# A change to a kernel

A Trainium2 kernel in raw Bass. Each change is traced through the code before it is run; then its result is given, and at the end why.

## The inputs

From the reference program:

~~~python
D_MODEL = 1024
BATCH = 1
SEQ = 256
DEPTH = 2
GDN_HEADS = 4
GDN_DK = 128
GDN_DV = 128
CONV_WIDTH = 4
GDN_CHUNK = 64
ATT_HEADS = 4
ATT_DH = 128
IDX_HEADS = 4
IDX_DH = 64
TOPK_MAX = 256
Q_BLOCK = 128
GLA_HEADS = 4
GLA_DK = D_MODEL // 2 // GLA_HEADS
GLA_DV = D_MODEL // GLA_HEADS
GLA_RANK = 16
GLA_TAU = 16.0
GLA_CHUNK = 64
N_GROUPS = 4
EXPERTS_PER_GROUP = 8
N_EXPERTS = N_GROUPS * EXPERTS_PER_GROUP
TOP_K_EXPERTS = 2
D_EXPERT = 512
MOE_BLOCK = 128
ROPE_THETA = 10000.0
EPS = 1e-6
GDN_QK = GDN_HEADS * GDN_DK
GDN_V = GDN_HEADS * GDN_DV
ATT_W = ATT_HEADS * ATT_DH
EVEN_SPLITS = [GDN_QK, GDN_QK, GDN_V, GDN_V, GDN_HEADS, GDN_HEADS,
               ATT_W, ATT_W, ATT_W, IDX_HEADS * IDX_DH, IDX_DH, IDX_HEADS]
EVEN_IN = int(sum(EVEN_SPLITS))
EVEN_MIX = GDN_V + ATT_W
ODD_SPLITS = [GLA_HEADS * GLA_DK, GLA_HEADS * GLA_DK, GLA_HEADS * GLA_DV,
              GLA_HEADS * GLA_DV, GLA_RANK]
ODD_IN = int(sum(ODD_SPLITS))
ODD_MIX = GLA_HEADS * GLA_DV
def setup_inputs(seed=0):
    out = dict(first_inputs(seed))
    for name, value in second_inputs(seed + 1).items():
        if name != "x":
            out[name + "_2"] = value
    return out
def setup_inputs(seed=0):
    import zlib
    import numpy as np
    out = dict(_drawn_inputs(seed))
    spreads = {}
    factors = {'norm_mix': 2.814,
     'gdn_dt_bias': 8.0,
     'gdn_out_norm': 6.363,
     'gla_b_gate2': 3.718,
     'gla_out_norm': 8.0,
     'router_group_b': 8.0,
     'router_exp_b': 5.638,
     'b_gate_2': 8.0,
     'b_forget_2': 64.0,
     'mla_q_norm_2': 8.0,
     'mla_kv_norm_2': 8.0,
     'conv_b_2': 5.904,
     'conv_ln_g_2': 7.117,
     'conv_ln_b_2': 8.0,
     'b_router_group_2': 8.0,
     'b_router_expert_2': 7.271}
    for name, (base, spread) in spreads.items():
        noise = np.random.default_rng([zlib.crc32(name.encode()), seed]).standard_normal(out[name].shape)
        drawn = base * np.exp(spread * noise) if base else spread * noise
        out[name] = jnp.asarray(drawn.astype(out[name].dtype))
    for name, factor in factors.items():
        out[name] = (out[name] * factor).astype(out[name].dtype)
    return out
~~~

## The kernel

This version passes the check below. Parts that the changes do not touch are left out, as marked.

~~~python
from contextlib import ExitStack
import concourse.bass as bass
import concourse.mybir as mybir
import numpy as np
ALU = mybir.AluOpType
ACT = mybir.ActivationFunctionType
F32 = mybir.dt.float32
I32 = mybir.dt.int32
U32 = mybir.dt.uint32
AX = mybir.AxisListType
P = 128
D = 1024
KD = D // P
S = 256
NT = S // P
H = 4
CH = 64
NCH = S // CH
# ... lines 19 to 23 left out
NR = 6
SLOT = 4096
# ... lines 26 to 30 left out
QA, KA, VA, ZA, BA, QB, KB, VB, QI, KI, WI = 0, 512, 1024, 1536, 2048, 2056, 2568, 3080, 3592, 3848, 3912
MIX2 = dict(cq=0, ckv=256, kr=384, sbq=416, sbv=928, conv=1184, fxq=1696, fxv=2208, ff=2464, gate=2468)
def constant_columns():
# ... lines 34 to 39 left out
    def rotation(half, heads, width, first=0):
        r = np.zeros((P, P))
        for h in range(heads):
            for j in range(half):
                a, b = first + h * width + j, first + h * width + half + j
# ... lines 45 to 56 left out
    c = {
# ... lines 58 to 68 left out
        "blk16": ((i[:, None] // 16) == (i[None, :] // 16)) * 1.0,
        "off16": ((i[:, None] // 16) != (i[None, :] // 16)) * 1.0,
# ... lines 71 to 76 stand in the diff
        "slots": np.broadcast_to(np.arange(1, CAP + 1), (P, CAP)),
        "iota": np.broadcast_to(np.arange(E), (P, E)),
        "inv": inv,
        "small": np.broadcast_to(np.array([1e-6, 1e-5, 1.0, np.log(128.0 ** -0.5), 0.0]), (P, 5)),
# ... lines 81 to 84 left out
def rows(v):
    return np.broadcast_to(np.asarray(v).reshape(1, -1), (P, np.asarray(v).size))
# ... lines 87 to 91 left out
def parameter_columns(a):
    c = {"c": cols(a["c"][0]), "final": cols(a["final_norm"])}
    for l in range(2):
        c[f"ada_b{l}"] = cols(a["ada_b"][l])
        c[f"norm_mix{l}"] = cols(a["norm_mix"][l])
        c[f"norm_ffn{l}"] = cols(a["norm_ffn"][l])
        c[f"rw{l}"] = router_columns(a["router_group_w"][l], a["router_exp_w"][l].transpose(1, 0, 2).reshape(D, E))
# ... lines 99 to 117 left out
class Engine:
# ... lines 119 to 124 left out
    def skip(self, name, n=1):
        base, k = self.seen.setdefault(name, (0, 0))
        self.seen[name] = (base, k + n)
    def due(self, name, n=1):
        if self.loops:
            assert name in self.loops[-1][0] or n == 0, f"{name} in a loop"
        self.skip(name, n)
        return self.value(name)
    def enter(self, i, per, start=0):
        saved = {}
        for name, k in per.items():
# ... lines 136 to 138 left out
        self.loops.append((per, saved))
    def leave(self, passes):
        per, saved = self.loops.pop()
        for name, k in per.items():
            assert self.seen[name][1] == k, (name, self.seen[name][1], k)
            base, n = saved[name]
# ... lines 145 to 151 stand in the diff
gates_ready gate_pre cums_ready cums_read decay_pre decay_ready qk_ready qkn_ready
mats_ready scales_ready tri_ready tri_read kv_ready kv_read
# ... lines 154 to 161 left out
stored
""".split()
# ... lines 164 to 170 stand in the diff
        for m in range(4):
            for n in ("step", "column", "row", "loaded", "up", "silu", "hid", "used"):
                sems[f"over_{n}{m}"] = ctx.enter_context(nc.semaphore(f"over_{n}{m}"))
        for s in range(NR):
            sems[f"slot{s}"] = ctx.enter_context(nc.semaphore(f"slot{s}"))
        def view(at, *dims):
            n = int(np.prod(dims))
            assert 0 <= at and at + n <= slab_words, (at, dims, slab_words)
            v = slab[:, at:at + n]
            if len(dims) == 2:
                v = v.rearrange("p (a b) -> p a b", a=dims[0])
            if len(dims) == 3:
                v = v.rearrange("p (a b c) -> p a b c", a=dims[0], b=dims[1])
            return v
        ring = view(0, NR, SLOT)
        VEC = NR * SLOT
        vec = view(VEC, vec_w)
        XO = VEC + vec_w
# ... lines 189 to 192 left out
        AO = HO + KD * S + 2 * S
        AEND = slab_words
        def v(name, *dims):
            at, n = vec_at[name]
            return view(VEC + at, *(dims or (n,)))
# ... lines 198 to 209 left out
        def over(ap, *dims):
            return ap.unsqueeze(1).broadcast_to([ap.shape[0], *dims, ap.shape[-1]])
        def along(ap, n):
            return ap.unsqueeze(len(ap.shape)).broadcast_to([*ap.shape, n])
        mm = nc.tensor.matmul
        V, A, G = nc.vector, nc.scalar, nc.gpsimd
# ... lines 216 to 218 left out
        def sl(s, k, at=0, n=None):
            w = SLOT // k
            return ring[:, s, :].rearrange("p (k n) -> p k n", k=k)[:, :, at:at + (n or w)]
        def fill_cols(w, c0, n, extra=()):
            def f(s):
                r = [(sl(s, KD, 0, n), kxn(w, c0, n))]
                at = n
                for c, m in extra:
                    r.append((sl(s, KD, at, m), kxn(w, c, m)))
                    at += m
                return r
            return f
        def ada_fills(l):
            return [fill_cols(a["ada_w"][l], 512 * j, 512) for j in range(12)]
# ... lines 233 to 241 stand in the diff
        def moe1_fills(l, i):
            def up(w, e):
                return lambda s: [(sl(s, KD), a[w][l, e].rearrange("(k p) n -> p k n", p=P))]
            def down(e):
                return lambda s: [(sl(s, 4), a["exp_w2"][l, e].rearrange("(k p) n -> p k n", p=P))]
            return [up(w, 2 * i + j) for w in ("exp_w1", "exp_w3") for j in range(2)] + [down(2 * i + j) for j in range(2)]
        def moe2_fills(l, i):
            def gate_up(e):
                def f(s):
                    return [(sl(s, KD, 256 * j, 256), a[w][l, e].rearrange("(k p) n -> p k n", p=P))
                            for j, w in enumerate(("w_exp_gate_2", "w_exp_up_2"))]
                return f
            def down(e):
                def f(s):
                    return [(sl(s, 4)[:, 2 * j:2 * j + 2, :],
# ... lines 257 to 259 left out
        def mix2_fills(l):
# ... lines 261 to 265 left out
            def gate(dc):
                def f(s):
                    return [(sl(s, KD)[:, :, 128 * n:128 * n + 128], kxn(w, MIX2["gate"] + n * D + dc * P, P))
                            for n in range(4)]
                return f
            def branch(j):
                def f(s):
                    return [(sl(s, 4)[:, 2 * i:2 * i + 2, :],
                             a["w_branch_2"][l, 2 * j + i].rearrange("(k p) n -> p k n", p=P)) for i in range(2)]
                return f
            return [fill_cols(w, 0, 416, ((MIX2["ff"], 4),)), fill_cols(w, MIX2["sbq"], 512),
                    fill_cols(w, MIX2["sbv"], 256, ((MIX2["fxv"], 256),)), fill_cols(w, MIX2["conv"], 512),
# ... lines 278 to 285 stand in the diff
        MOE2_FREE = [1, 1, 2, 3, 3, 4]
        UNITS = {1: 3, 2: 4}
        PASSES = {1: E // 2, 2: E // 4}
# ... lines 289 to 291 left out
        def _(sp):
            sp.dma_start(xT, a["xT"].rearrange("(k p) n -> p k n", p=P)).then_inc(sems["inputs_in"], 16)
            at = [0, 0, [None] * NR]
            def fill(f, free):
                s = at[0] % NR
                if at[2][s] is not None:
                    sp.wait_ge(sems["unit_done"], at[2][s])
                for dst, src in f(s):
                    sp.dma_start(dst, src).then_inc(sems[f"slot{s}"], 16)
                at[2][s] = free
                at[0] += 1
            def phase(fills, free, units):
                for f, u in zip(fills, free):
                    fill(f, at[1] + u)
                at[1] += units
            def experts(l, kind, pass_fills, free):
                first, units, passes = at[1], UNITS[kind], PASSES[kind]
                for f, u in zip(pass_fills(l, 0), free):
                    fill(f, first + u)
                with sp.Fori(1, passes) as i:
                    for j, f in enumerate(pass_fills(l, i)):
                        s = (at[0] + j) % NR
                        sp.wait_ge(sems["unit_done"], (i - 1) * units + (first + free[j]))
                        for dst, src in f(s):
                            sp.dma_start(dst, src).then_inc(sems[f"slot{s}"], 16)
                at[1] = first + passes * units
# ... lines 318 to 325 stand in the diff
                experts(l, 1, moe1_fills, MOE1_FREE)
            for l in range(2):
                phase(mix2_fills(l), MIX2_FREE, MIX2_UNITS)
                experts(l, 2, moe2_fills, MOE2_FREE)
            sp.wait_ge(sems["x_ready"], 7)
            sp.dma_start(out.rearrange("(k p) n -> p k n", p=P), xT).then_inc(sems["stored"], 16)
            sp.wait_ge(sems["stored"], 16)
        PER = AO
        modc = view(PER, 48)
# ... lines 335 to 342 stand in the diff
            q.e.wait_ge(sems[f"slot{s}"], q.due(f"slot{s}", 16 * dmas))
            return s
        def accumulate(out_ap, pairs):
            for n, (lhs, rhs) in enumerate(pairs):
                ins = mm(out_ap, lhs, rhs, start=(n == 0), stop=(n == len(pairs) - 1), skip_group_check=True)
            return ins
        class Units:
            def __init__(self, q):
                self.q, self.n = q, 0
            def bank(self):
                if self.n >= 4:
                    q = self.q
                    q.e.wait_ge(sems["lin_read"], q.due("lin_read"))
                self.n += 1
                return (self.n - 1) % 4
            def end(self):
                q = self.q
                q.e.wait_ge(sems["lin_read"], q.due("lin_read", min(4, self.n)))
        def pe_features(u, s, src, c0, n=2, k=KD):
            b = u.bank()
            for j in range(n):
                ins = accumulate(psum[:, b, S * j:S * j + S],
                                 [(sl(s, k)[:, i, c0 + P * j:c0 + P * j + P], src[:, i, :]) for i in range(k)])
            ins.then_inc(sems["unit_done"], 1)
        def pe_tokens(u, s, src, c0, n, tile, k=KD):
            b = u.bank()
            accumulate(psum[:, b, 0:n], [(src[:, i, P * tile:P * tile + P], sl(s, k)[:, i, c0:c0 + n])
                                         for i in range(k)]).then_inc(sems["unit_done"], 1)
        def act_unit(q, b, dst, func=ACT.Copy, n=512, shape=None, **kw):
            q.e.wait_ge(sems["unit_done"], q.due("unit_done"))
# ... lines 373 to 375 left out
            return A.activation(dst, src, func, **kw).then_inc(sems["lin_read"], 1)
        def pe_square_sum(q, sq, chunks=KD, dst=None, n=S):
            q.e.wait_ge(sems["sq_ready"], q.due("sq_ready"))
            accumulate(banks(7, 1, n) if dst is None else dst,
# ... lines 380 to 386 left out
        def act_norm(q):
            A.activation(NSQ, xT, ACT.Square).then_inc(sems["sq_ready"], 1)
            act_rstd(q, rstd[:, 0, :], banks(7, 1, S), D, EPS6).then_inc(sems["rstd_ready"], 1)
        def dve_norm(q, gain, shift, dst):
            q.e.wait_ge(sems["rstd_ready"], q.due("rstd_ready"))
            V.tensor_tensor(dst, xT, over(rstd[:, 0, :], KD), ALU.mult).then_inc(sems["dve_step"], 1)
            q.e.wait_ge(sems["dve_step"], q.due("dve_step"))
            for k in range(KD):
                if shift is None:
                    ins = V.tensor_scalar(dst[:, k, :], dst[:, k, :], gain[:, k:k + 1], None, ALU.mult)
                else:
# ... lines 398 to 415 stand in the diff
                                   op0=ALU.add, op1=ALU.mult).then_inc(sems["dve_step"], 1)
            q.e.wait_ge(sems["dve_step"], q.due("dve_step"))
        def pe_out(q, src):
            u = Units(q)
            for j in range(2):
                s = slot(q)
                for n in range(2):
                    pe_features(u, s, src, 2 * P * n)
            q.skip("lin_read", 3)
        def dve_residual(q, gate0):
            for b in range(4):
                q.e.wait_ge(sems["unit_done"], q.due("unit_done"))
                for j in range(2):
                    k = 2 * b + j
                    ins = V.scalar_tensor_tensor(out=xT[:, k, :], in0=psum[:, b, S * j:S * j + S],
                                                 scalar=modc[:, gate0 + k:gate0 + k + 1], in1=xT[:, k, :],
                                                 op0=ALU.mult, op1=ALU.add)
                if b < 3:
                    ins.then_inc(sems["lin_read"], 1)
            q.skip("lin_read", 3)
            return ins
        class Attention:
# ... lines 438 to 452 left out
                                       op0=ALU.mult, op1=op).then_inc(sems["dve_step"], 1)
                q.e.wait_ge(sems["dve_step"], q.due("dve_step"))
# ... lines 455 to 463 left out
                V.reciprocal(self.sums[:, t, :], self.sums[:, t, :]).then_inc(sems["dve_step"], 1)
                q.e.wait_ge(sems["dve_step"], q.due("dve_step"))
# ... lines 466 to 475 left out
            def act_turned(self, q):
                q.e.wait_ge(sems["turned"], q.due("turned"))
                A.activation(self.pT, banks(4, 3, H, 3, P), ACT.Copy).then_inc(sems["turned_read"], 1)
            def pe_values(self, q, v_of, out_of):
                q.e.wait_ge(sems["turned_read"], q.due("turned_read"))
                for j in range(H):
                    h = self.order[j]
                    o = out_of(h)
                    mm(o, v_of(h, 0), self.pT[:, j, 0:2, :].rearrange("p a b -> p (a b)"), start=True, stop=False,
                       skip_group_check=True)
                    ins = mm(o[:, P:S], v_of(h, 1), self.pT[:, j, 2, :], start=False, stop=True, skip_group_check=True)
# ... lines 487 to 491 left out
        PI = 3.1415925
        pre = view(A0, 12, S + 3)
# ... lines 494 to 499 stand in the diff
        qi, ki = view(R0 + 3072, 2, S), view(R0 + 3584, S)
        cosA, sinA, cosI, sinI = (view(R0 + 3840 + S * j, S) for j in range(4))
# ... lines 502 to 508 left out
            V.tensor_copy(tab_f, tab_pos).then_inc(sems["dve_step"], 1)
            q.e.wait_ge(sems["dve_step"], q.due("dve_step"))
            for j, pos in ((0, 0), (1, 0), (2, 1)):
                V.tensor_scalar(tab_r, tab_f[:, pos, :], inv[:, j:j + 1], None, ALU.mult).then_inc(sems["dve_step"], 1)
                q.e.wait_ge(sems["dve_step"], q.due("dve_step"))
                V.tensor_scalar(tab_k, tab_r, 1.0 / TWO_PI, ROUND, ALU.mult, ALU.add).then_inc(sems["dve_step"], 1)
                q.e.wait_ge(sems["dve_step"], q.due("dve_step"))
                V.tensor_scalar(tab_k, tab_k, ROUND, None, ALU.subtract).then_inc(sems["dve_step"], 1)
                q.e.wait_ge(sems["dve_step"], q.due("dve_step"))
                V.scalar_tensor_tensor(out=tab_r, in0=tab_k, scalar=-C1, in1=tab_r, op0=ALU.mult, op1=ALU.add).then_inc(sems["dve_step"], 1)
                q.e.wait_ge(sems["dve_step"], q.due("dve_step"))
                V.scalar_tensor_tensor(out=tab_r, in0=tab_k, scalar=-C2, in1=tab_r, op0=ALU.mult, op1=ALU.add).then_inc(sems["dve_step"], 1)
                q.e.wait_ge(sems["dve_step"], q.due("dve_step"))
                V.tensor_scalar(tab_arg[:, j, 0, :], tab_r, PI, -PI, ALU.min, ALU.max)
                V.tensor_scalar(tab_r, tab_r, np.pi / 2, None, ALU.add).then_inc(sems["dve_step"], 1)
                q.e.wait_ge(sems["dve_step"], q.due("dve_step"))
                V.tensor_scalar(tab_k, tab_r, PI, -TWO_PI, ALU.is_gt, ALU.mult).then_inc(sems["dve_step"], 1)
                q.e.wait_ge(sems["dve_step"], q.due("dve_step"))
                V.tensor_tensor(tab_r, tab_r, tab_k, ALU.add).then_inc(sems["dve_step"], 1)
                q.e.wait_ge(sems["dve_step"], q.due("dve_step"))
                ins = V.tensor_scalar(tab_arg[:, j, 1, :], tab_r, PI, -PI, ALU.min, ALU.max)
                if j < 2:
                    ins.then_inc(sems["dve_step"], 1)
                    q.e.wait_ge(sems["dve_step"], q.due("dve_step"))
# ... lines 533 to 539 left out
        def pe_even_in(q):
            u = Units(q)
            q.e.wait_ge(sems["norm_ready"], q.due("norm_ready"))
            for j in range(3):
                s = slot(q)
# ... lines 545 to 552 left out
            ins.then_inc(sems["unit_done"], 1)
# ... lines 554 to 557 left out
            ins.then_inc(sems["unit_done"], 1)
# ... lines 559 to 590 left out
        def dve_conv(q):
            q.e.wait_ge(sems["lin_read"], q.due("lin_read", 6))
# ... lines 593 to 602 left out
                    ins.then_inc(sems["dve_step"], 1)
                    q.e.wait_ge(sems["dve_step"], q.due("dve_step"))
# ... lines 605 to 618 left out
        def dve_rope(q):
            q.e.wait_ge(sems["lin_read"], q.due("lin_read", 11))
# ... lines 621 to 625 left out
                V.tensor_tensor(x, x, over(c, n), ALU.mult).then_inc(sems["dve_step"], 1)
                q.e.wait_ge(sems["dve_step"], q.due("dve_step"))
                ins = V.tensor_tensor(x, x, t1[:, 0:n, :], ALU.add)
                if n > 1:
                    ins.then_inc(sems["dve_step"], 1)
                    q.e.wait_ge(sems["dve_step"], q.due("dve_step"))
# ... lines 632 to 640 left out
        def act_relu(q):
            for t in range(NT):
# ... lines 643 to 645 left out
                A.activation(relu, banks(4 + 2 * t, 2, H, S), ACT.Relu, scale=1.0).then_inc(sems["relu_ready"], 1)
        def dve_keep(q, t):
            q.e.wait_ge(sems["relu_ready"], q.due("relu_ready"))
# ... lines 649 to 651 left out
                    V.tensor_scalar(score, relu[:, n, :], w, None, ALU.mult).then_inc(sems["dve_step"], 1)
                    q.e.wait_ge(sems["dve_step"], q.due("dve_step"))
                else:
                    V.scalar_tensor_tensor(out=score, in0=relu[:, n, :], scalar=w, in1=score,
                                           op0=ALU.mult, op1=ALU.add).then_inc(sems["dve_step"], 1)
                    q.e.wait_ge(sems["dve_step"], q.due("dve_step"))
# ... lines 658 to 663 left out
                V.max(best, work).then_inc(sems["dve_step"], 1)
                q.e.wait_ge(sems["dve_step"], q.due("dve_step"))
                V.match_replace(work, best, work, TAKEN).then_inc(sems["dve_step"], 1)
                q.e.wait_ge(sems["dve_step"], q.due("dve_step"))
            V.tensor_scalar(keep[:, t, :], work, (NEG + TAKEN) / 2, OFF, ALU.is_gt, ALU.mult).then_inc(sems["dve_step"], 1)
            q.e.wait_ge(sems["dve_step"], q.due("dve_step"))
            return V.tensor_tensor(keep[:, t, :], keep[:, t, :], causal, ALU.add)
# ... lines 671 to 680 stand in the diff
            q.e.wait_ge(sems["attn_ready"], q.due("attn_ready"))
            A.activation(mix[:, 4:8, :], banks(0, 2, H, S), ACT.Copy).then_inc(sems["attn_read"], 1)
        def dve_sparse(q):
            for t in range(NT):
                dve_keep(q, t).then_inc(sems["dve_step"], 1)
                q.e.wait_ge(sems["dve_step"], q.due("dve_step"))
# ... lines 687 to 730 left out
            q.e.wait_ge(sems["dve_step"], q.due("dve_step"))
            V.scalar_tensor_tensor(out=g2, in0=g1, scalar=-1.0, in1=g1, op0=ALU.mult, op1=ALU.max).then_inc(sems["dve_step"], 1)
            q.e.wait_ge(sems["dve_step"], q.due("dve_step"))
# ... lines 734 to 743 left out
            V.tensor_tensor(g1, g1, g3, ALU.add).then_inc(sems["dve_step"], 1)
            q.e.wait_ge(sems["dve_step"], q.due("dve_step"))
# ... lines 746 to 762 left out
            V.tensor_copy(cN, psum[:, 6, 0:TH]).then_inc(sems["dve_step"], 1)
            q.e.wait_ge(sems["dve_step"], q.due("dve_step"))
# ... lines 765 to 874 left out
        def dve_inverse(q):
# ... lines 876 to 880 left out
            V.tensor_tensor(Lt, b02, blk, ALU.mult).then_inc(sems["dve_step"], 1)
            q.e.wait_ge(sems["dve_step"], q.due("dve_step"))
# ... lines 883 to 902 left out
            V.tensor_tensor(kv, kv, wide, ALU.subtract).then_inc(sems["tri_read"], 1)
            q.e.wait_ge(sems["tri_ready"], q.due("tri_ready"))
# ... lines 905 to 917 stand in the diff
                ins.then_inc(sems["dstate_ready"], 1)
                for h in range(H):
                    o = banks(4, 2, H, S)[:, h, CH * c:CH * c + CH]
                    mm(o, Sst[:, h, :], cv[:, h, CH * c:CH * c + CH], start=True, stop=False, skip_group_check=True)
# ... lines 922 to 929 stand in the diff
            q.e.wait_ge(sems["state_ready"], q.due("state_ready"))
            for c in range(NCH):
# ... lines 932 to 936 left out
                if c < NCH - 1:
# ... lines 938 to 944 left out
            q.skip("dstate_ready")
            q.skip("scan_out")
            q.skip("state_ready", NCH - 1)
        def act_delta_out(q):
            q.e.wait_ge(sems["scan_out"], q.due("scan_out", NCH))
# ... lines 950 to 961 left out
            V.tensor_tensor(mix[:, 0:H, :], banks(4, 2, H, S), nsq[:, H:, :], ALU.mult).then_inc(sems["dve_step"], 1)
            q.e.wait_ge(sems["dve_step"], q.due("dve_step"))
# ... lines 964 to 978 left out
        def act_even(q):
# ... lines 980 to 982 left out
            act_delta_norm(q)
            act_delta_norm2(q)
# ... lines 985 to 994 stand in the diff
            q.e.wait_ge(sems["attn_read"], q.due("attn_read"))
            dve_gates(q)
# ... lines 997 to 1003 left out
            dve_residual(q, 16).then_inc(sems["x_ready"], 1)
            q.e.wait_ge(sems["x_ready"], q.due("x_ready"))
        gq, gk = view(A0, H, S), view(A0 + 1024, H, S)
        gv = view(A0 + 2048, NT, D)
# ... lines 1008 to 1015 left out
        ebl = view(A0 + 17664, H * NCH)
        gsq = hT
        def pe_gla_in(q):
            u = Units(q)
            q.e.wait_ge(sems["norm_ready"], q.due("norm_ready"))
            s = slot(q)
            accumulate(psum[0:16, 5, 0:S], [(sl(s, KD)[:, k, 0:16], hT[:, k, :]) for k in range(KD)])\
                .then_inc(sems["unit_done"], 1)
            for j in range(2):
                s = slot(q)
                for n in range(2):
                    pe_features(u, s, hT, 2 * P * n)
                if j == 0:
                    q.e.wait_ge(sems["glr_ready"], q.due("glr_ready"))
# ... lines 1030 to 1032 left out
            for j in range(2):
                s = slot(q)
                for t in range(NT):
                    pe_tokens(u, s, hT, 0, 512, t)
            for j in range(2):
                s = slot(q)
# ... lines 1039 to 1041 left out
        def act_gla_in(q):
            q.e.wait_ge(sems["unit_done"], q.due("unit_done"))
            A.activation(glr[0:16, :], psum[0:16, 5, 0:S], ACT.Copy).then_inc(sems["glr_ready"], 1)
# ... lines 1045 to 1056 left out
        def dve_gla_gates(q):
# ... lines 1058 to 1061 left out
            ins.then_inc(sems["dve_step"], 1)
            q.e.wait_ge(sems["dve_step"], q.due("dve_step"))
            V.scalar_tensor_tensor(out=eq, in0=la, scalar=-1.0, in1=la, op0=ALU.mult, op1=ALU.max).then_inc(sems["gexp_pre"], 1)
            q.e.wait_ge(sems["gexp_ready"], q.due("gexp_ready"))
            V.scalar_tensor_tensor(out=ek, in0=la, scalar=0.0, in1=eq, op0=ALU.min, op1=ALU.subtract).then_inc(sems["dve_step"], 1)
            q.e.wait_ge(sems["dve_step"], q.due("dve_step"))
            for h in range(H):
                ins = V.tensor_tensor_scan(la[:, h, :], v("run"), ek[:, h, :], 0.0, ALU.mult, ALU.add)
            ins.then_inc(sems["dve_step"], 1)
            q.e.wait_ge(sems["dve_step"], q.due("dve_step"))
            c = la.rearrange("p h (c i) -> p (h c) i", i=CH)
            mid, last = c[:, :, CH // 2 - 1], c[:, :, CH - 1]
            cut = 80.0 * TAU
            V.tensor_tensor(eq.rearrange("p h (c i) -> p (h c) i", i=CH), c, along(mid, CH), ALU.subtract).then_inc(sems["dve_step"], 1)
            q.e.wait_ge(sems["dve_step"], q.due("dve_step"))
# ... lines 1077 to 1079 left out
            V.tensor_copy(ebl, last).then_inc(sems["gscan_ready"], 1)
# ... lines 1081 to 1092 left out
        def dve_gla_qk(q):
            q.e.wait_ge(sems["gexp_ready"], q.due("gexp_ready"))
            q.e.wait_ge(sems["lin_read"], q.due("lin_read", 12))
# ... lines 1096 to 1119 left out
        def pe_gla_scan(q):
            q.e.wait_ge(sems["att_read"], q.due("att_read"))
            outs = banks(4, 4, 2 * H, S)
            for c in range(NCH):
# ... lines 1124 to 1130 left out
                for h in range(H):
                    for i in range(2):
                        o = outs[:, 2 * h + i, CH * c:CH * c + CH]
                        mm(o, gS[:, h, P * i:P * i + P], eb[:, h, CH * c:CH * c + CH], start=True, stop=False, skip_group_check=True)
                        ins = mm(o, gv[:, t, S * h + P * i:S * h + P * i + P], att[:, par, t * H + h, :], start=False, stop=True,
                                 skip_group_check=True)
# ... lines 1137 to 1147 left out
        def act_gla_out(q):
            q.e.wait_ge(sems["scan_out"], q.due("scan_out", NCH))
# ... lines 1150 to 1182 left out
        def dve_gla(q):
# ... lines 1184 to 1189 left out
            dve_residual(q, 16).then_inc(sems["x_ready"], 1)
            q.e.wait_ge(sems["x_ready"], q.due("x_ready"))
# ... lines 1192 to 1220 left out
        def pe_route(q, src, rw):
# ... lines 1222 to 1232 left out
            accumulate(psum[:, 7, 192:224], [(ones, chosen[:, t, :]) for t in range(NT)]).then_inc(sems["ranks_ready"], 1)
# ... lines 1234 to 1308 left out
        def act_route(q):
# ... lines 1310 to 1314 left out
            A.activation(xN, banks(0, 4, NT, D), ACT.Copy).then_inc(sems["tokens_ready"], 1)
# ... lines 1316 to 1332 left out
        def pe_pair(q, kind, pair, first, last):
# ... lines 1334 to 1367 left out
            for half in range(2):
                for f in range(fc):
                    for e in range(2):
                        row = f if kind == 1 else 2 * e + f
                        ins = mm(psum[CAP * e:CAP * e + CAP, 2 + half, :], hidT[:, f, CAP * e:CAP * e + CAP],
                                 sl(down[e], 4)[:, row, 512 * half:512 * half + 512], start=(f == 0), stop=(f == fc - 1),
                                 skip_group_check=True)
# ... lines 1375 to 1379 left out
        def act_gathered(q):
            q.e.wait_ge(sems["gathered"], q.due("gathered"))
            A.activation(xg[:, 0:4, :], banks(2, 1, 4, P), ACT.Copy).then_inc(sems["xg_ready"], 1)
# ... lines 1383 to 1385 left out
        def act_pair(q, kind, last):
# ... lines 1387 to 1392 left out
            A.activation(hidT[:, 0:f // P, :], banks(0, 1, f // P, P), ACT.Copy).then_inc(sems["hidT_ready"], 1)
            q.e.wait_ge(sems["unit_done"], q.due("unit_done", 2 if kind == 1 else 1))
            A.activation(ysl[:, 0:512], psum[:, 2, :], ACT.Copy).then_inc(sems["results_ready"], 1)
# ... lines 1396 to 1412 left out
        def experts_of(i, g, pairs, ahead=0):
            first = 2 * (i * pairs + g + ahead)
            return slice(first, first + 2) if isinstance(first, int) else bass.ds(first, 2)
        PAIRS = {1: 1, 2: 2}
        def pe_experts(q, kind, passes):
            n = PAIRS[kind]
            per = {f"slot{(q.slot + j) % NR}": 16 * kind for j in range(NR)}
# ... lines 1420 to 1558 left out
        def pe_mix2_in(q, l):
            u = Units(q)
            q.e.wait_ge(sems["x_ready"], q.due("x_ready", 5 if l == 0 else 1))
# ... lines 1562 to 1606 left out
        def act_mix2_in(q):
# ... lines 1608 to 1611 left out
            A.activation(km[CH:96, :, :], psum[CH:96, 1, S:2 * S].unsqueeze(1).broadcast_to([32, H, S]), ACT.Copy)\
                .then_inc(sems["lin_read"], 1)
# ... lines 1614 to 1634 left out
            for j in range(2):
                q.e.wait_ge(sems["unit_done"], q.due("unit_done"))
                A.activation(qm[0:96, 2 * j:2 * j + 2, :], psum[0:96, n % 4, :].rearrange("p (a b) -> p a b", a=2), ACT.Copy)\
                    .then_inc(sems["lin_read"], 1)
                n += 1
            for j in range(2):
                q.e.wait_ge(sems["unit_done"], q.due("unit_done"))
                A.activation(km[0:CH, 2 * j:2 * j + 2, :], psum[0:CH, n % 4, :].rearrange("p (a b) -> p a b", a=2), ACT.Copy)\
                    .then_inc(sems["lin_read"], 1)
# ... lines 1644 to 1653 left out
        def dve_conv2(q, l):
            q.e.wait_ge(sems["lin_read"], q.due("lin_read", 11))
# ... lines 1656 to 1674 left out
        def pe_sums(q, src, sq, n):
            q.e.wait_ge(sems["sq_ready"], q.due("sq_ready"))
            accumulate(psum[:, 7, 0:S], [(ones, src[:, k, :]) for k in range(n)])
            accumulate(psum[:, 7, S:2 * S], [(ones, sq[:, k, :]) for k in range(n)]).then_inc(sems["moment_ready"], 1)
        def dve_variance(q, n):
            q.e.wait_ge(sems["moment_ready"], q.due("moment_ready"))
# ... lines 1681 to 1715 left out
        def dve_mla(q):
            q.e.wait_ge(sems["rot_ready"], q.due("rot_ready"))
            q.e.wait_ge(sems["lin_read"], q.due("lin_read", 5))
# ... lines 1719 to 1733 left out
        def act_branch(q, branch):
            q.e.wait_ge(sems["attn_ready"], q.due("attn_ready"))
            A.activation(ys[:, 2 * branch:2 * branch + 2, :], banks(0, 1, 2, S), ACT.Copy).then_inc(sems["attn_read"], 1)
# ... lines 1737 to 1847 left out
        def act_merge(q, l):
            b = w2("b_gate_2", l)
            for half in range(2):
                for j in range(4):
                    dc = 4 * half + j
                    for n in range(4):
# ... lines 1854 to 1857 left out
                        if n % 2 == 1:
                            ins.then_inc(sems["lin_read"], 1)
                q.skip("unit_done", 4)
            q.skip("unit_done", 4)
        def dve_merge(q):
            for half in range(2):
                q.skip("unit_done", 8)
                q.e.wait_ge(sems["lin_read"], q.due("lin_read", 8))
# ... lines 1866 to 1873 left out
            for b in range(4):
# ... lines 1875 to 1878 left out
                ins.then_inc(sems["lin_read" if b < 3 else "conv_sum"], 1)
            q.skip("lin_read", 3)
# ... lines 1881 to 1905 left out
        def dve_mix2(q, l):
            q.skip("unit_done", 16)
# ... lines 1908 to 1918 left out
        def _(pe):
            q = Engine(pe)
# ... lines 1921 to 1929 stand in the diff
                pe_square_sum(q, NSQ)
                pe_moe(q, l, hT, 1)
# ... lines 1932 to 1937 left out
        def _(act):
            q = Engine(act)
            act.dma_start(vec, a["vec"]).then_inc(sems["inputs_in"], 16)
            for j, n in enumerate(("positions", "positions_2")):
                act.dma_start(tab_pos[:, j, :], a[n].broadcast_to([P, S])).then_inc(sems["inputs_in"], 16)
            q.e.wait_ge(sems["inputs_in"], q.due("inputs_in", 64))
# ... lines 1944 to 1953 stand in the diff
                    act_gla(q)
                q.e.wait_ge(sems["x_ready"], q.due("x_ready"))
                act_norm(q)
                act_moe(q, l, 1)
            q.e.wait_ge(sems["x_ready"], q.due("x_ready"))
# ... lines 1959 to 1964 left out
        @block.vector
        def _(dve):
# ... lines 1967 to 1972 stand in the diff
                dve_norm(q, coef, modc[:, 0:8], hT).then_inc(sems["norm_ready"], 1)
                if l == 0:
# ... lines 1975 to 1981 left out
                dve_norm(q, coef, modc[:, 24:32], hT).then_inc(sems["norm_ready"], 1)
                dve_moe(q, l, 1)
                dve_moe_add(q).then_inc(sems["x_ready"], 1)
                q.e.wait_ge(sems["x_ready"], q.due("x_ready"))
            dve_norm(q, v("final"), None, xT).then_inc(sems["x_ready"], 1)
            q.e.wait_ge(sems["x_ready"], q.due("x_ready"))
            for l in range(2):
# ... lines 1989 to 1992 left out
                dve_ln(q, w2("ln2_g_2", l), w2("ln2_b_2", l)).then_inc(sems["x_ready"], 1)
                q.e.wait_ge(sems["x_ready"], q.due("x_ready"))
# ... lines 1995 to 2000 left out
BIG = ["ada_w", "even_w_in", "even_w_out", "gla_w_in", "gla_w_out", "exp_w1", "exp_w3", "exp_w2", "w_in_2", "mla_w_uq_2",
# ... lines 2002 to 2020 left out
~~~

## The check

Each version is built for the chip and then run in the instruction-level simulator with its race detector on. The run must end, and the outputs must be finite and agree with the reference within bounds. A version can fail by a data race, a semaphore race, a deadlock, NaN or inf, wrong values, a read of memory that it has not written, or a refusal by the build. The simulator fills memory that was never written with NaN and refuses most reads of bytes that still belong to an earlier tile.

## Change 1, to the kernel above

~~~diff
--- before.py
+++ after.py
@@ -71,6 +71,7 @@
         "causal": causal.reshape(NT, P, S).transpose(1, 0, 2),
         "strict": np.concatenate([strict[0:P], strict[P:, P:]], 1),
         "half": half,
+        "quarters": (i % 32 == 0) * 1.0,
         "zeros": np.zeros((P, P)),
         "par": np.stack([i < CH, i >= CH], 1) * 1.0,
         "run": np.broadcast_to((np.arange(S) % CH != 0) * 1.0, (P, S)),
@@ -145,7 +146,7 @@
             self.seen[name] = (base, n + passes * k)
 SIGNALS = """
 dve_step act_step pe_step pool_step
-inputs_in moment_ready glr_ready x_ready unit_done lin_read silu_c mod_ready
+inputs_in moment_ready glr_ready x_ready unit_done lin_read silu_c mod_ready ada_copied ada_columns ada_read
 sq_ready sum_ready rstd_ready norm_ready
 table_arg table_ready conv_done conv_silu rot_ready rope_ready dots_ready relu_ready keep_ready
 logits_ready max_ready exp_ready probs_ready turned turned_read attn_ready attn_read
@@ -164,7 +165,7 @@
 def build(nc, a, vec_at, vec_w, out):
     ctx = ExitStack()
     with ctx:
-        slab_words = NR * SLOT + vec_w + 2 * KD * S + 2 * S + 18400
+        slab_words = NR * SLOT + vec_w + 2 * KD * S + 2 * S + 18450
         slab = ctx.enter_context(nc.sbuf_tensor("slab", [P, slab_words], F32))
         psum = ctx.enter_context(nc.psum_tensor("psum", [P, 8, 512], F32))
         sems = {n: ctx.enter_context(nc.semaphore(n)) for n in SIGNALS}
@@ -233,9 +234,10 @@
         def out_fills(w):
             return [fill_cols(w, 512 * j, 512) for j in range(2)]
         even_w = a["even_w_in"][0]
-        even_fills = [fill_cols(even_w, QA, 512), fill_cols(even_w, KA, 512), fill_cols(even_w, VA, 512),
+        even_in_fills = [fill_cols(even_w, QA, 512), fill_cols(even_w, KA, 512), fill_cols(even_w, VA, 512),
                       fill_cols(even_w, QI, 324, ((BA, 8),)), fill_cols(even_w, QB, 512), fill_cols(even_w, KB, 512),
-                      fill_cols(even_w, VB, 512), fill_cols(even_w, ZA, 512)] + out_fills(a["even_w_out"][0])
+                      fill_cols(even_w, VB, 512), fill_cols(even_w, ZA, 512)]
+        even_fills = even_in_fills + ada_fills(1) + out_fills(a["even_w_out"][0])
         gla_w = a["gla_w_in"][0]
         gla_fills = [fill_cols(gla_w, 3072, 16)] + [fill_cols(gla_w, 512 * j, 512) for j in range(6)] \
             + out_fills(a["gla_w_out"][0])
@@ -278,8 +280,8 @@
                     fill_cols(w, MIX2["fxq"], 512), ukv] + [gate(dc) for dc in range(4)] + [branch(0), branch(1)] \
                 + [gate(dc) for dc in range(4, KD)] + out_fills(a["w_o_2"][l])
         ADA_FREE = [j + 1 for j in range(12)]
-        EVEN_FREE = [2, 4, 6, 9, 11, 13, 15, 17, 19, 21]
-        EVEN_UNITS = 21
+        EVEN_FREE = [2, 4, 6, 9, 11, 13, 15, 17] + [18 + j for j in range(12)] + [31, 33]
+        EVEN_UNITS = 33
         GLA_FREE = [1, 3, 5, 7, 9, 11, 13, 15, 17]
         GLA_UNITS = 17
         MOE1_FREE = [1, 1, 2, 2, 3, 3]
@@ -318,8 +320,8 @@
                 for j in range(6):
                     at[2][(at[0] + j) % NR] = at[1] - units + free[j]
             for l in range(2):
-                phase(ada_fills(l), ADA_FREE, 12)
                 if l == 0:
+                    phase(ada_fills(0), ADA_FREE, 12)
                     phase(even_fills, EVEN_FREE, EVEN_UNITS)
                 else:
                     phase(gla_fills, GLA_FREE, GLA_UNITS)
@@ -335,8 +337,11 @@
         coef = view(PER + 48, KD)
         silc = view(PER + 56, KD)
         s12 = view(PER + 64, NT, 12)
-        rstd = view(PER + 96, 2, S)
-        A0 = PER + 96 + 2 * S
+        mod_raw = view(PER + 96, 48)
+        rstd = view(PER + 144, 2, S)
+        A0 = PER + 144 + 2 * S
+        ADA_EARLY = 4
+        ADA = 6 * D // 512
         def slot(q, dmas=1):
             s = q.slot % NR
             q.slot += 1
@@ -398,18 +403,44 @@
                     ins = V.tensor_scalar(dst[:, k, :], dst[:, k, :], gain[:, k:k + 1], shift[:, k:k + 1],
                                           ALU.mult, ALU.add)
             return ins
-        def pe_ada(q, l):
-            if l == 0:
-                q.e.wait_ge(sems["silu_c"], q.due("silu_c"))
-            for j in range(12):
-                s = slot(q)
-                for n in range(4):
-                    ins = accumulate(psum[:, 0, 4 * j + n:4 * j + n + 1],
-                                     [(sl(s, KD)[:, k, P * n:P * n + P], silc[:, k:k + 1]) for k in range(KD)])
-                ins.then_inc(sems["unit_done"], 1)
+        def pe_ada_rows(q, bank):
+            s = slot(q)
+            for r in range(KD // 4):
+                for g in range(4):
+                    k = 4 * r + g
+                    ins = mm(psum[32 * g:32 * g + 32, bank, :], silc[:, k:k + 1].broadcast_to([P, 32]), sl(s, KD)[:, k, :],
+                             start=(r == 0), stop=(r == KD // 4 - 1), skip_group_check=True)
+            ins.then_inc(sems["unit_done"], 1)
+        def pe_ada_columns(q, j, bank):
+            q.e.wait_ge(sems["ada_copied"], q.due("ada_copied"))
+            for n in range(4):
+                ins = mm(psum[:, bank, n:n + 1], ada_rows[:, j % 2, P * n:P * n + P], v("quarters"), start=True, stop=True)
+            ins.then_inc(sems["ada_columns"], 1)
+        def act_ada_rows(q, j, bank):
+            q.e.wait_ge(sems["unit_done"], q.due("unit_done"))
+            A.activation(ada_rows[:, j % 2, :], psum[:, bank, :], ACT.Copy).then_inc(sems["ada_copied"], 1)
+        def act_ada_columns(q, j, bank):
+            q.e.wait_ge(sems["ada_columns"], q.due("ada_columns"))
+            A.activation(mod_raw[:, 4 * j:4 * j + 4], psum[:, bank, 0:4], ACT.Copy)\
+                .then_inc(sems["ada_read" if j < ADA - 1 else "mod_ready"], 1)
+        def pe_ada(q, first, last, b):
+            for j in range(first, last + 1):
+                if j < last:
+                    if j >= first + 2:
+                        q.e.wait_ge(sems["ada_read"], q.due("ada_read"))
+                    pe_ada_rows(q, b + j % 2)
+                if j > first:
+                    pe_ada_columns(q, j - 1, b + (j - 1) % 2)
+            q.skip("ada_read", min(2, last - first) - (last == ADA))
+        def act_ada(q, first, last, b):
+            for j in range(first, last + 1):
+                if j < last:
+                    act_ada_rows(q, j, b + j % 2)
+                if j > first:
+                    act_ada_columns(q, j - 1, b + (j - 1) % 2)
         def dve_ada(q, l):
-            q.e.wait_ge(sems["unit_done"], q.due("unit_done", 12))
-            V.tensor_tensor(modc, psum[:, 0, 0:48], v(f"ada_b{l}"), ALU.add).then_inc(sems["dve_step"], 1)
+            q.e.wait_ge(sems["mod_ready"], q.due("mod_ready"))
+            V.tensor_tensor(modc, mod_raw, v(f"ada_b{l}"), ALU.add).then_inc(sems["dve_step"], 1)
             q.e.wait_ge(sems["dve_step"], q.due("dve_step"))
         def dve_coef(q, half, gain):
             V.scalar_tensor_tensor(out=coef, in0=modc[:, 24 * half + 8:24 * half + 16], scalar=1.0, in1=gain,
@@ -494,6 +525,7 @@
         cv = view(A0 + 3108, 12, S)
         zs = view(A0 + 6180, H, S)
         mix = view(A0 + 7204, KD, S)
+        ada_rows = view(A0 + 7204, 2, 512)
         R0 = A0 + 9252
         qb, kb = view(R0, H, S), view(R0 + 1024, H, S)
         vb = view(R0 + 2048, NT, 512)
@@ -671,10 +703,13 @@
         def pe_sparse(q):
             pe_dots(q)
             sa.pe_logits(q, lambda j, t: (qb[:, j, P * t:P * t + P], kb[:, j, :]))
+            q.e.wait_ge(sems["relu_ready"], q.due("relu_ready", 2))
+            pe_ada(q, 0, ADA_EARLY, 4)
             sa.pe_turn(q)
             sa.pe_values(q, lambda h, t: vb[:, t, P * h:P * h + P], lambda h: banks(0, 2, H, S)[:, h, :])
         def act_sparse(q):
             act_relu(q)
+            act_ada(q, 0, ADA_EARLY, 4)
             for t in range(NT):
                 sa.act_exp(q, t)
             sa.act_turned(q)
@@ -905,13 +940,18 @@
             V.tensor_tensor(kv, kv, wide, ALU.add).then_inc(sems["tri_read"], 1)
             q.e.wait_ge(sems["tri_ready"], q.due("tri_ready"))
             V.tensor_copy(wT, b02).then_inc(sems["tri_read"], 1)
+        def ada_of_chunk(c):
+            per = (ADA - ADA_EARLY) // NCH
+            return ADA_EARLY + per * c, ADA_EARLY + per * c + per
         def pe_delta_scan(q):
             q.e.wait_ge(sems["state_ready"], q.due("state_ready"))
             for c in range(NCH):
                 t, par = c // 2, c % 2
+                first, last = ada_of_chunk(c)
                 for h in range(H):
                     ins = mm(psum[:, 0, P * h:P * h + P], wT[:, t * H + h, :], Sst[:, h, :], start=True, stop=True)
                 ins.then_inc(sems["wstate_ready"], 1)
+                pe_ada_rows(q, 2)
                 q.e.wait_ge(sems["vnew_ready"], q.due("vnew_ready"))
                 for h in range(H):
                     ins = mm(psum[:, 1, P * h:P * h + P], kd[:, par, t * H + h, :], vnew[:, h, :], start=True, stop=True)
@@ -922,8 +962,21 @@
                     ins = mm(o, vnew[:, h, :], decT[:, t * H + h, CH * par:CH * par + CH], start=False, stop=True,
                              skip_group_check=True)
                 ins.then_inc(sems["scan_out"], 1)
+                pe_ada_rows(q, 3)
+                pe_ada_columns(q, first, 2)
+                pe_ada_columns(q, first + 1, 3)
                 if c < NCH - 1:
+                    q.e.wait_ge(sems["ada_read"], q.due("ada_read", 2))
                     q.e.wait_ge(sems["state_ready"], q.due("state_ready"))
+            q.e.wait_ge(sems["ada_read"], q.due("ada_read"))
+            q.e.wait_ge(sems["mod_ready"], q.due("mod_ready"))
+        def act_delta_ada(q):
+            for c in range(NCH):
+                first, last = ada_of_chunk(c)
+                for j in range(first, last):
+                    act_ada_rows(q, j, 2 + j - first)
+                for j in range(first, last):
+                    act_ada_columns(q, j, 2 + j - first)
         def dve_delta_scan(q):
             V.memset(vnew, 0.0)
             V.memset(Sst, 0.0).then_inc(sems["state_ready"], 1)
@@ -985,10 +1038,11 @@
             act_gates(q)
             act_decay(q)
             act_mats(q)
+            act_delta_ada(q)
             act_delta_out(q)
             q.skip("unit_done", 4)
         def dve_even(q):
-            q.skip("unit_done", 17)
+            q.skip("unit_done", 17 + ADA)
             dve_conv(q)
             dve_rope(q)
             dve_sparse(q)
@@ -1921,9 +1975,11 @@
             q.slot = 0
             q.e.wait_ge(sems["inputs_in"], q.due("inputs_in", 64))
             for l in range(2):
-                pe_ada(q, l)
                 pe_square_sum(q, NSQ)
                 if l == 0:
+                    q.e.wait_ge(sems["silu_c"], q.due("silu_c"))
+                    pe_ada(q, 0, ADA, 0)
+                    q.e.wait_ge(sems["mod_ready"], q.due("mod_ready"))
                     pe_even(q)
                 else:
                     pe_gla(q)
@@ -1944,10 +2000,11 @@
             A.activation(silc, v("c"), ACT.Silu).then_inc(sems["silu_c"], 1)
             act_tables(q)
             for l in range(2):
-                q.skip("unit_done", 12)
                 if l > 0:
                     q.e.wait_ge(sems["x_ready"], q.due("x_ready"))
                 act_norm(q)
+                if l == 0:
+                    act_ada(q, 0, ADA, 0)
                 if l == 0:
                     act_even(q)
                 else:
@@ -1967,6 +2024,7 @@
             q = Engine(dve)
             q.e.wait_ge(sems["inputs_in"], q.due("inputs_in", 64))
             dve_tables(q)
+            q.skip("unit_done", ADA)
             for l in range(2):
                 dve_ada(q, l)
                 dve_coef(q, 0, v(f"norm_mix{l}"))
~~~

### Trace

1. Hunks in order.
- Constant `"quarters"`, one value per partition, joins `vec`.
- New semaphores `ada_copied`, `ada_columns`, `ada_read`; the slab's tail grows by 50 words.
- `even_fills` gains `ada_fills(1)` between the eight input fills and the two output fills.
- `EVEN_FREE` and `EVEN_UNITS` become 33-based; layer 1's own ada phase is removed.
- `mod_raw` (48 words) is inserted, and `rstd` and `A0` move by 48.
- `pe_ada` is rewritten as rows plus columns; ACT gets copies; `dve_ada` reads `mod_raw`.
- `ada_rows` aliases `mix[:, 0:4]`.
- `pe_sparse`/`act_sparse` run ada 0..3 on banks 4 and 5.
- The delta scan runs ada 4..11 on banks 2 and 3.
- Counting changes: skips on ACT and DVE, and PE order.

2. Space. The tail holds 18450 words; `A0` starts 144+512=656 in, leaving 17794 (before: 18400-608=17792). The last printed view, `ebl` at A0+17664, takes 16. It fits. Total growth is about 51 words per partition; no sum is needed.

3. `quarters`. `(i % 32 == 0) * 1.0` looks one-dimensional, since `blk16` uses `i[:, None]`. Would packing take it? The packing lines are left out. `causal` enters as three-dimensional, so packing flattens per partition; `v("quarters")` then gives a [P, 1] view. PE waits `inputs_in` 64 before reading it. No fault is shown.

4. Row matmul. The stationary is `silc[:, k:k+1].broadcast_to([P, 32])`: K=128, M=32, a step-0 read of SBUF. The moving side is 512 fp32 and the output is one whole bank. Outputs start at partitions 0, 32, 64, 96, which the Trainium skill's TensorE page allows as column tiles. Order: r=0 g=0..3 with start, then r=1 g=0..3 accumulating. Does start for g=1 clear g=0's bits? The PSUM page puts the cleared region at bank × written quadrants, so each g is separate. Quadrant g then holds the sum over k=g and k=4+g, on all 32 of its rows. All 128 partitions are written before ACT copies them.

5. Column matmul. Output [p, n] is the sum over i of `ada_rows[i, 128n+p] * quarters[i]`, one row per quadrant, hence all eight k. It lands in `mod_raw[:, 4j+n]`, the same place the old `4 * j + n` used. The values agree. Each column is a single start/stop matmul, so clearing bank bits harms no accumulation.

6. Layer 0 loop, `pe_ada(q, 0, 12, 0)`. j=0: rows 0 to bank 0. j=1: rows 1 to bank 1, then columns 0 into bank 0 after `ada_copied`>=1. j=2: wait `ada_read`>=1 (columns 0 read), rows 2 into bank 0, columns 1. j=11: wait `ada_read`>=10, rows 11 into bank 1. j=12: columns 11. Waits total 10; the skip is min(2,12)-1=1, giving 11. ACT increments `ada_read` for j=0..10, 11 times, and j=11 gives `mod_ready`. The counts match.

7. Can ACT overwrite an `ada_rows` half that PE still reads? Rows j goes into half j%2; ACT has by then waited in `act_ada_columns` for j-2, so `ada_columns`>=j-1. Closed by that wait.

8. PE skips `ada_read` number 11 yet reuses bank 0 in `pe_even_in`. It waits `mod_ready`, attached to ACT's later copy. The PSUM page calls ScalarE's queue strict FIFO, and the j=10 copy precedes the j=11 copy; `dve_residual` also signals only the second of two reads of a bank. Ordered on that basis.

9. Start order. PE does `pe_square_sum` first; ACT does `act_norm`, whose Square feeds it, then `act_ada`. `silu_c` was raised before `act_tables`. DVE waits `mod_ready` in `dve_ada`. No cycle. Because PE's sum precedes its first ada rows, ACT's writes to `ada_rows` come after `NSQ` is read, wherever `NSQ` lies.

10. Fill order. Old: 12+10 slots, experts, 12+9. New: 12+22, experts, 9. At layer 0's experts the slot index is 34 rather than 22, both 4 mod 6; before layer 1's experts both give 43. PE consumes 8 inputs, 4 early, 8 in the scan, 2 outputs, in fill order. Frees: the early fills are finished at units 18..21, the scan's at 22..29, output at 31 and 33. The first ada fill of the phase reuses fill 2's slot, free at 6; no fill waits on work behind it.

11. `unit_done`. ACT: 12, then 17+4+8 and skip 4 = 33. DVE: skip 12, skip 29, residual 4 = 33. Removed layer-1 skips and waits of 12 are replaced inside these. They match.

12. Early part, banks 4 and 5. ACT's relu reads `banks(4 + 2 * t, 2, H, S)`, so banks 4..7. PE waits `relu_ready` by 2 and `act_relu` raises it once per t. Whether PE counts it elsewhere is not printed; no printed PE line does. DVE's `dve_keep` frees the second relu without needing PE's ada, so no cycle appears. `ada_read`: j=2 waits 12, j=3 waits 13, skip 2 makes 15; ACT raises 4 on top of 11 = 15.

13. `pe_turn` then reuses banks 4..6 while columns 2 and 3 were not waited on by PE. ACT performs `act_ada` before `act_exp`; exponentials pass through DVE to the probabilities that the turn needs. The waits inside `pe_turn` are left out, but this data dependence orders it.

14. Scan. Chunk 0 (j=4,5): wstate in bank 0, rows 4 in bank 2, dstate in bank 1, outputs in banks 4-5, rows 5 in bank 3, columns 4 and 5, then `ada_read`>=17. Chunks 1 and 2 reach 19 and 21. Chunk 3: ACT raises `ada_read` to 22 for j=10 and `mod_ready` for j=11; PE waits 22 and then `mod_ready`=2. ACT has finished `act_mats` and waits only on PE; DVE waits only on scan signals. No cycle, no shared bank.

15. Who last read banks 2 and 3 before chunk 0? Those lines are left out in part. PE starts only on `state_ready`, from a DVE memset behind the whole of `dve_inverse`. DVE readers are earlier in its FIFO. Nothing printed contradicts this.

16. `ada_rows` against `mix`. It covers A0+7204..8227, `mix[:, 0:4]`; `zs` ends at 7204 and ACT's attention output goes to `mix[:, 4:8]`. DVE writes `mix[:, 0:H]` in the delta output after ACT's norm, which follows `act_delta_ada`, and that waited for every `ada_columns`. Hidden scratch in the same words cannot be ruled out, but no printed view overlaps.

17. `mod_raw` reuse: ACT's layer-1 writes follow PE work that waited `norm_ready`, after `dve_ada(0)`. `dve_ada(1)` waits `mod_ready`=2. Ordered.

18. Weighing. No printed line gives a fault. The riskiest access is `ada_rows` inside `mix[:, 0:4]`, closed by ACT's last `ada_columns` wait before `act_delta_out`. Remaining doubt lies in unprinted scratch and packing lines. The forecast is a pass.

Verdict before the run: it passes the check (chance of passing: 82 in 100).

### Result

The version passed the check.

## Why change 1 passed

A near version deadlocked:

~~~text
DeadlockException: Deadlock detected!
simulate(): machine quiescent with 28 timeline(s) still parked — deadlock:
  core 0 I-125: parked on SemWait { wait: SyncWait { sync_type: semaphore, id: 108, ant_name: Some("unit_done"), wait_mode: sem_ge_imm, wait_value: Some(43), wait_reg: None }, receive_overhead_ns: 0 }
  core 0 I-1501: parked on SemWait { wait: SyncWait { sync_type: semaphore, id: 111, ant_name: Some("mod_ready"), wait_mode: sem_ge_imm, wait_value: Some(3), wait_reg: None }, receive_overhead_ns: 12 }
[cut]
~~~

From that version to this one:

~~~diff
--- before.py
+++ after.py
@@ -970,5 +970,5 @@
                     q.e.wait_ge(sems["state_ready"], q.due("state_ready"))
             q.e.wait_ge(sems["ada_read"], q.due("ada_read"))
-            q.e.wait_ge(sems["mod_ready"], q.due("mod_ready", 2))
+            q.e.wait_ge(sems["mod_ready"], q.due("mod_ready"))
         def act_delta_ada(q):
             for c in range(NCH):
~~~

The change could most easily have broken in the `mod_ready` count. `act_ada_columns` raises `ada_read` except for the twelfth column copy, `j` = 11, which raises `mod_ready`. The whole program does that twice: in layer 0's `act_ada(q, 0, ADA, 0)`, and in the last chunk of `act_delta_ada`. PE consumes the first after `pe_ada(q, 0, ADA, 0)`, so `q.e.wait_ge(sems["mod_ready"], q.due("mod_ready"))` at the end of `pe_delta_scan` asks for 2, which ACT reaches. `ada_read` also balances: 11 + 4 + 7 = 22, PE's last wait on it.

The near version had `q.due("mod_ready", 2)`, so that wait became 1 + 2 = 3. The message prints `mod_ready` with `wait_value: Some(3)`: this is likely PE's wait. The printed code raises only 2 before it, so it never returns.

The other entry, `unit_done` at 43, is likely the loader reusing the first output slot, free at 12 + 31. PE stopped at 12 + 29 = 41, before the output projection, so 43 is out of reach. The deciding rule comes from the code: a wait must not exceed the increments that can precede it. The message confirms it.

The trace in hindsight. The forecast was right. Step 14 decided it: it carried `ada_read` to 22 and `mod_ready` to 2, and the near run shows the wait hanging when the second number is 3. Recounted, the unit and semaphore totals of steps 6, 10, 11 and 12 agree with the code. One number in step 10 is wrong: before layer 1's experts the loader's `at[0]` is 49 in both versions, not 43, because `experts` also calls `fill` for the six fills of its first pass. Both 43 and 49 are 1 mod 6, so the step's conclusion stands. Steps 3, 13, 15 and 16 rested partly on left-out lines: the packing of constants, the waits inside `pe_turn`, the last readers of banks 2 and 3, and scratch in the words of `ada_rows`. The pass settles these for the simulator's run only; it shows nothing for the chip.

To carry over. When a change gives the last item of a loop a different semaphore, count its increments over the whole program, and check that each later wait asks for no more than can have been raised before it.
